# A change to a kernel

A Trainium2 kernel in Tile for eight cores. Each change is traced through the code before it is run; then its result is given, and at the end why.

## The inputs

From the reference program:

~~~python
D_MODEL = 1024
BATCH = 1
SEQ = 512
DEPTH = 2
GRID_W = 64
CTX_LEN = 256
EPS = 1e-6
D_BRANCH = D_MODEL // 2
N_BRANCH = 3
HEAD_DIM = 64
ATT_HEADS = D_BRANCH // HEAD_DIM
ATT_KV_HEADS = ATT_HEADS // 4
WINDOW = 128
ATT_BLOCK = 128
ROPE_BASE = 10000.0
HG_DK = 128
HG_HEADS = D_BRANCH // HG_DK
HG_DV = D_BRANCH // HG_HEADS
HG_CHUNK = 64
MLP_CHUNK = 128
MLP_GROUP_DIM = 128
MLP_GROUPS = D_BRANCH // MLP_GROUP_DIM
D_FF = -(-8 * D_MODEL // (3 * 256)) * 256
IN_SPLITS = (ATT_HEADS * HEAD_DIM, ATT_KV_HEADS * HEAD_DIM, ATT_KV_HEADS * HEAD_DIM,
             D_BRANCH, D_BRANCH, D_BRANCH, D_BRANCH, D_BRANCH,
             D_BRANCH, D_BRANCH, N_BRANCH * D_MODEL)
D_IN = sum(IN_SPLITS)
kernel_name = "hybrid_gated_parallel_dit_block"
_drawn_inputs = setup_float32
def setup_float32(seed: int = 0) -> dict:
    key = jax.random.key(0)
    ks = jax.random.split(key, 24)
    nrm = lambda k, shape, s: jax.random.normal(k, shape, jnp.float32) * s
    D = D_MODEL
    return {
        'x': nrm(ks[0], (BATCH, SEQ, D), 1.0),
        'c': nrm(ks[1], (BATCH, D), 1.0),
        'ctx': nrm(ks[2], (BATCH, CTX_LEN, D), 1.0),
        'c_ctx': nrm(ks[3], (D,), 1.0),
        'w_ada': nrm(ks[4], (DEPTH, D, 6 * D), 0.5 * D ** -0.5),
        'b_ada': nrm(ks[5], (DEPTH, 6 * D), 0.02),
        'norm1_g': 1.0 + nrm(ks[6], (DEPTH, D), 0.02),
        'norm2_g': 1.0 + nrm(ks[7], (DEPTH, D), 0.02),
        'w_in': nrm(ks[8], (DEPTH, D, D_IN), D ** -0.5),
        'attn_sink': nrm(ks[9], (DEPTH, ATT_HEADS), 1.0),
        'hg_lb_logits': nrm(ks[10], (DEPTH, 2, D_BRANCH), 1.0),
        'hg_norm_g': 1.0 + nrm(ks[11], (DEPTH, D_BRANCH), 0.02),
        'mlp_v_norm_g': 1.0 + nrm(ks[12], (DEPTH, D_BRANCH), 0.02),
        'mlp_v_norm_b': nrm(ks[13], (DEPTH, D_BRANCH), 0.02),
        'mlp_ws': nrm(ks[14], (DEPTH, MLP_GROUPS, MLP_CHUNK, MLP_CHUNK), MLP_CHUNK ** -0.5),
        'mlp_bs': 1.0 + nrm(ks[15], (DEPTH, MLP_GROUPS, MLP_CHUNK), 0.02),
        'w_branch': nrm(ks[16], (DEPTH, N_BRANCH, D_BRANCH, D), D_BRANCH ** -0.5),
        'w_out': nrm(ks[17], (DEPTH, D, D), D ** -0.5),
        'w_ffn_gate': nrm(ks[18], (DEPTH, D, D_FF), D ** -0.5),
        'w_ffn_up': nrm(ks[19], (DEPTH, D, D_FF), D ** -0.5),
        'w_ffn_down': nrm(ks[20], (DEPTH, D_FF, D), D_FF ** -0.5),
        'final_norm_g': 1.0 + nrm(ks[21], (D,), 0.02),
    }
def setup_float32(seed=0):
    import zlib
    import numpy as np
    out = dict(_drawn_inputs(seed))
    spreads = {}
    factors = {'ctx': 3.551,
     'norm1_g': 5.764,
     'norm2_g': 6.793,
     'attn_sink': 8.0,
     'hg_lb_logits': 8.0,
     'hg_norm_g': 8.0,
     'mlp_v_norm_g': 8.0,
     'mlp_v_norm_b': 8.0,
     'mlp_bs': 8.0,
     'final_norm_g': 2.743}
    for name, (base, spread) in spreads.items():
        noise = np.random.default_rng([zlib.crc32(name.encode()), seed]).standard_normal(out[name].shape)
        drawn = base * np.exp(spread * noise) if base else spread * noise
        out[name] = __import__('jax').numpy.asarray(drawn.astype(out[name].dtype))
    for name, factor in factors.items():
        out[name] = (out[name] * factor).astype(out[name].dtype)
    return out
def setup_inputs():
    return {k: jnp.asarray(v).astype(jnp.bfloat16) for k, v in setup_float32(0).items()}
~~~

## The kernel

This version passes the check below. Parts that the changes do not touch are left out, as marked.

~~~python
import numpy as np
import ml_dtypes
import concourse.bass as bass
from concourse import mybir
BF = mybir.dt.bfloat16
F32 = mybir.dt.float32
ALU = mybir.AluOpType
ACT = mybir.ActivationFunctionType
AX = mybir.AxisListType
G8 = [list(range(8))]
ALL = ("core_a", "core_b", "hbm")
EPS = 1e-6
# ... lines 13 to 26 left out
def _consts():
    i = np.arange(128)
    I, Pp = i[:, None], i[None, :]
    lev, msk = [], []
# ... lines 31 to 49 left out
        lev.append(np.concatenate(blocks, axis=1))
        msk.append(np.concatenate(masks, axis=1))
    lev = np.stack(lev).astype(ml_dtypes.bfloat16)
# ... lines 53 to 82 left out
    return lev, msk, misc, cs
def kernel(tc, ins, outs):
# ... lines 85 to 97 left out
    with st:
        P1 = st.enter_context(tc.sbuf_pool(name="p1", bufs=1))
# ... lines 100 to 102 left out
        def bank(name, tag, dt=F32):
            return PS.tile([128, 512 if dt == F32 else 1024], dt, name=name, tag=tag, bufs=2)
        def bank2(name):
            return PS.tile([128, 2, 512], F32, name=name, tag="sp", bufs=1)
        def t1(shape, dt, name, **kw):
            return P1.tile(shape, dt, name=name, tag=name, **kw)
        def bc(ap, axis, shape):
            return ap.unsqueeze(axis).to_broadcast(shape)
        def hold(dma, on):
            if on is not None:
                tc.add_manual_dep(dma.ins, on.ins.name, mybir.DependencyInfo(mybir.DependencyClass.Sync, mybir.DependencyReason.DATA),
                                  reason="exchange first")
        mm = nc.tensor.matmul
        V = nc.vector
        A_ = nc.scalar
# ... lines 118 to 121 left out
        set_ln()
        xrow = P1.tile([96, 1024], BF, name="xrow", tag="g_d")
        nc.sync.dma_start(out=xrow[0:64, :], in_=ins["x"][0])
        nc.sync.dma_start(out=xrow[64:96, :], in_=ins["ctx"][0])
        vrow = t1([34, 128], BF, "vrow")
# ... lines 127 to 136 stand in the diff
        ADA = {"a": (0, 0, 2, "wbc", 16), "b": (0, 2048, 4, "SC", 66), "c": (1, 0, 6, "SA", 70)}
        wada = {}
        def load_ada(key, on=None):
            l, c0, nb, tg, _ = ADA[key]
            w = P1.tile([128, 8, nb * 128], BF, name=f"wada{key}", tag=tg)
            v = ins["w_ada"][l].rearrange("(k p) n -> p k n", p=128)
            hold(nc.sync.dma_start(out=w[:], in_=v[:, :, bass.ds(c0 + pid * (nb * 128), nb * 128)]), on)
            wada[key] = w
        load_ada("a")
        brow = P1.tile([1, 772], BF, name="brow", tag="vn")
# ... lines 147 to 149 left out
        def cols(l, dst, off, n, on=None):
            v = ins["w_in"][l].rearrange("(k p) n -> p k n", p=128)
            hold(nc.sync.dma_start(out=dst, in_=v[:, :, bass.ds(off, n)]), on)
        def load_winR(l, on=None):
            wr = P1.tile([128, 8, 384], BF, name=f"winR{l}", tag="winR")
            cols(l, wr[:, :, 256:384], 1280 + d_dir * 512 + d_hd * 128, 128, on)
            cols(l, wr[:, :, 128:256], 2304 + d_hd * 128, 128, on)
            wR[l] = wr
            if l == 1:
                load_winV(l, on)
        def load_winV(l, on=None):
            cols(l, wR[l][:, :, 64:128], 3840 + pid * 64, 64, on)
            cols(l, wR[l][:, :, 0:64], 640 + d_kv * 64, 64, on)
        def load_winA(l, on=None):
            wt = P1.tile([128, 8, 384], BF, name=f"winA{l}", tag="winA")
            cols(l, wt[:, :, 128:256], 768 + d_hd * 128, 128, on)
            if l == 0:
                load_winV(l, on)
            cols(l, wt[:, :, 0:64], pid * 64, 64, on)
            cols(l, wt[:, :, 64:128], 512 + d_kv * 64, 64, on)
            cols(l, wt[:, :, 256:320], 2816 + pid * 64, 64, on)
            cols(l, wt[:, :, 320:384], 3328 + pid * 64, 64, on)
            wA[l] = wt
        def load_winG(l, on=None):
# ... lines 174 to 176 left out
        load_winR(0)
        nc.sync.dma_start(out=wrow[32:36, :], in_=ins["b_ada"][0, bass.ds(2048 + pid * 512, 512)].rearrange("(k p) -> k p", p=128))
        nc.sync.dma_start(out=wrow[36:42, :], in_=ins["b_ada"][1, bass.ds(pid * 768, 768)].rearrange("(k p) -> k p", p=128))
        nc.sync.dma_start(out=wrow[0:16, :], in_=ins["norm2_g"][:].rearrange("l (k p) -> (l k) p", p=128))
        nc.sync.dma_start(out=wrow[16:24, :], in_=ins["hg_norm_g"][:].rearrange("l (k p) -> (l k) p", p=128))
        nc.sync.dma_start(out=wrow[24:32, :], in_=ins["final_norm_g"][:].rearrange("(k p) -> k p", p=128))
        bo = 0
        for (key, n) in (("mlp_bs", 128), ("mlp_v_norm_g", 64), ("mlp_v_norm_b", 64), ("hg_lb_logits", 128), ("attn_sink", 1)):
            for l in range(2):
                src_ = ins[key][l, 0] if key in ("mlp_bs", "hg_lb_logits") else ins[key][l]
# ... lines 187 to 189 left out
        for l in range(2):
            nc.sync.dma_start(out=wsr[:, l, :], in_=ins["mlp_ws"][l, 0])
        wbr = [[None] * 3, [None] * 3]
# ... lines 193 to 215 left out
        def load_wd(l, i, on):
            v = ins["w_ffn_down"][l].rearrange("(r x) n -> x r n", r=8)
            M = 128 if i < 2 else 96
# ... lines 219 to 236 left out
        for h in range(2):
            pt = bank(f"xt{h}", "b1", BF)
# ... lines 239 to 262 left out
        def ada(key):
            l, c0, nb, _, bo_ = ADA[key]
            ps = bank(f"ada{key}", "pt")
            for i in range(nb):
                for k in range(8):
                    mm(ps[:, 2 * i:2 * i + 2], wada[key][:, k, i * 128:(i + 1) * 128], scT[:, k, :], start=(k == 0), stop=(k == 7))
            mine = P1.tile([128, 2 * nb], F32, name=f"adam{key}", tag=f"adam{key}")
            V.tensor_tensor(mine[:].rearrange("p (i w) -> p i w", w=2), ps[:, 0:2 * nb].rearrange("p (i w) -> p i w", w=2),
                            bc(vv(bo_, nb), 2, [128, nb, 2]), ALU.add)
            allv = P1.tile([128, 8, 2 * nb], F32, name=f"adaa{key}", tag=f"adaa{key}")
            collect([([(allv[:], mine[:], "ag")], [allv[:]])], "ada")
            adav[key] = allv[:].rearrange("p r (i w) -> p (r i) w", w=2).rearrange("p (v j) w -> p v j w", j=8)
# ... lines 275 to 280 left out
        def ada_2(key):
# ... lines 282 to 285 left out
            V.scalar_tensor_tensor(A2[:], v[:, o + 2], 1.0, bc(n2g[l], 2, [128, 8, 2]), ALU.add, ALU.mult)
# ... lines 287 to 290 left out
        def warm(n):
            pz = bank("pz", "b1")
            for _ in range(n):
                mm(pz[:], ident, lev[:, 0:512], start=True, stop=True)
        def warm0(n):
            pz = bank("pz", "b1")
            for _ in range(n):
                mm(pz[:, 0:384], ident, misc[:, 256:640], start=True, stop=True)
# ... lines 299 to 305 left out
        def norm_rs(w):
            lo, hi, _ = SEG[w]
            n = hi - lo
            ps = bank("nps", "b1")
            for k in range(8):
                mm(ps[:, 0:n], onesD[:], sqt[w][:, k, :], start=(k == 0), stop=(k == 7))
# ... lines 312 to 314 left out
        def norm_xa(w, A):
# ... lines 316 to 318 left out
            V.tensor_tensor(xa[:], xT[:, :, lo:hi], bc(A[:, :, w], 2, [128, 8, n]), ALU.mult)
# ... lines 320 to 326 left out
        def norm_send(w, xa, B):
# ... lines 328 to 330 left out
            for a in range(0, 8, kn):
                V.tensor_tensor(xa[:, a:a + kn], xa[:, a:a + kn], bc(rst[w][:], 1, [128, kn, n]), ALU.mult)
                V.tensor_tensor(hs[:, a:a + kn], xa[:, a:a + kn], bc(B[:, a:a + kn, w], 2, [128, kn, n]), ALU.add)
# ... lines 334 to 337 left out
        for w in range(2):
            lo, hi, _ = SEG[w]
            n = hi - lo
            norm_rs(w)
            hs = P1.tile([128, 8, n], BF, name=f"hs{w}", tag=f"hs{w}")
# ... lines 343 to 348 stand in the diff
        def vv(off, n):
            return vT[:, off:off + n]
        n1g = [vv(18, 8), vv(26, 8)]
        n2g = [vv(34, 8), vv(42, 8)]
        fng = vv(58, 8)
        cth = t1([128, 16], F32, "cth")
        A_.activation(cth[:], vv(0, 16), ACT.Exp, scale=-1.0)
        V.tensor_scalar(cth[:], cth[:], UMAX, 1.0, ALU.min, ALU.add)
        V.reciprocal(cth[:], cth[:])
# ... lines 358 to 372 stand in the diff
        hT = [hx0, hc0]
        first = None
        def modulate(w, k, eng):
            h_ = hT[w]
            a_, b_ = adaS[0]["A1"][:, k, w:w + 1], adaS[0]["B1"][:, k, w:w + 1]
            if eng == "v":
                return V.tensor_scalar(h_[:, k, :], h_[:, k, :], a_, b_, ALU.mult, ALU.add)
            return A_.activation(h_[:, k, :], h_[:, k, :], ACT.Identity, scale=a_, bias=b_)
# ... lines 381 to 386 left out
        def row_consts():
            for (o, n) in ((0, 512), (512, 256)):
                pb = bank("pbc", "b1")
                mm(pb[:, 0:n], ones1[:], brow[0:1, o:o + n], start=True, stop=True)
                V.tensor_copy(bcs[:, o:o + n], pb[:, 0:n])
        bsb = [bcs[:, 0:128], bcs[:, 128:256]]
        vgb = [bcs[:, 256:320], bcs[:, 320:384]]
        vbb = [bcs[:, 384:448], bcs[:, 448:512]]
        lbl = [bcs[:, 512:640], bcs[:, 640:768]]
        load_winA(0, first)
        lev = t1([128, 1153], BF, "lev")
        hold(nc.sync.dma_start(out=lev[:], in_=lev_d[bass.ds(d_dir, 1)].rearrange("a p n -> p (a n)")), first)
# ... lines 399 to 409 left out
        def lower_bound():
            V.tensor_tensor(lbd[:], lbl[0], lbl[1], ALU.subtract)
            A_.activation(lbd[:], lbd[:], ACT.Exp)
            V.tensor_scalar(lbd[:], lbd[:], UMAX, 1.0, ALU.min, ALU.add)
            V.reciprocal(lbv[:], lbd[:])
            V.tensor_scalar(olb[:], lbv[:], -1.0, 1.0, ALU.mult, ALU.add)
        vslot = [i + d_dir * (1 - 2 * i) for i in range(2)] + [2 + i + d_dir * (3 - 2 * i) for i in range(4)]
        QS = 0.5 * 128 ** -0.5
        def layer(l, hx, hc):
            need = l == 0
            S = adaS[l]
            W = 96 if need else 64
            LO = 0 if need else 2
            wr, wa = wR[l], wA[l]
            segs = SEG if need else SEG[:1]
# ... lines 425 to 428 left out
            kr = P1.tile([128, 6, 128], BF, name="kr", tag="kr")
            nhi = P1.tile([128, 6, 128], BF, name="nhi", tag="nhi")
            mark = {}
            def lhs(tt, k):
                return hc[:, k, 128 * tt:128 * tt + 128] if tt < 2 else hx[:, k, 128 * (tt - 2):128 * (tt - 1)]
            def rowp(tt, tag):
                ps = bank("rowp", tag)
                for t in (tt, tt + 1):
                    o = (t - tt) * 256
                    for k in range(8):
                        i_ = mm(ps[:, o:o + 256], lhs(t, k), wr[:, k, 128:384], start=(k == 0), stop=(k == 7))
                        mark.setdefault("first", i_)
                        if tt < 2:
                            mark.setdefault("ctx", i_)
                pv_ = ps[:].rearrange("p (t n) -> p t n", t=2)
                A_.activation(u[:, tt:tt + 2, :], pv_[:, :, 128:256], ACT.Exp, scale=-1.0)
                V.tensor_copy(rv[:, tt:tt + 2, 128:256], pv_[:, :, 0:128])
            def rowv(a, b, tag):
                ps = bank("rowv", tag)
                for t in range(a, b):
                    o = (t - a) * 128
                    for k in range(8):
                        mm(ps[:, o:o + 128], lhs(t, k), wr[:, k, 0:128], start=(k == 0), stop=(k == 7))
                return lambda: A_.copy(rv[:, a:b, 0:128], ps[:, 0:(b - a) * 128].rearrange("p (t n) -> p t n", n=128))
            def fgate(a, b):
# ... lines 454 to 456 left out
                if l == 1:
                    lu = P1.tile([128, 4, 128], F32, name="lu", tag="scr3", bufs=2)
                    V.tensor_tensor(lu[:, 0:n], u[:, a:b], bc(lbv[:], 1, [128, n, 128]), ALU.mult)
                A_.activation(e1[:, a:b], nl[:, a:b], ACT.Exp, scale=-1.0)
                if l == 1:
                    A_.activation(lu[:, 0:n], lu[:, 0:n], ACT.Ln, bias=1.0)
                    V.tensor_tensor(nl[:, a:b], nl[:, a:b], lu[:, 0:n], ALU.subtract)
                    V.tensor_tensor(e1[:, a:b], e1[:, a:b], bc(olb[:], 1, [128, n, 128]), ALU.mult)
                V.tensor_copy(nhi[:, a:b], nl[:, a:b])
                V.tensor_tensor(kr[:, a:b], u[:, a:b], e1[:, a:b], ALU.mult)
            def projx(w_, ct, tag):
                px = bank("px", tag) if isinstance(tag, str) else tag
                for k in range(8):
                    mm(px[:], w_[:, k, ct * 128:(ct + 1) * 128], hx[:, k, :], start=(k == 0), stop=(k == 7))
                return px
            def projc(w_, ct, tag):
                pc = bank("pc", tag) if isinstance(tag, str) else tag
                for k in range(8):
                    mm(pc[:, 0:256], w_[:, k, ct * 128:(ct + 1) * 128], hc[:, k, :], start=(k == 0), stop=(k == 7))
                return pc
            rowp(2, "pa")
            if need:
# ... lines 479 to 482 left out
            rowp(4, "pt")
            fgate(2, 6)
            rowp(0, "pa")
            qT = P1.tile([128, 768], BF, name="qT", tag="qT")
            tq = P1.tile([128, 768], F32, name="tq", tag="scr3", bufs=2)
            qp = bank2("qp")
            projx(wa, 1, qp[:, 0, :])
            ev_va = rowv(2, 6, "pt")
            if need:
                projc(wa, 1, qp[:, 1, :])
            ev_vb = rowv(0, 2, "pt")
# ... lines 494 to 499 stand in the diff
            def qmul(a, b, h):
                V.scalar_tensor_tensor(qT[:, a:b], tq[:, a:b], 1.0, qp[:, h, 0:b - a], ALU.add, ALU.mult)
            qtanh(256, 768, 0)
            if need:
# ... lines 504 to 506 left out
            if not need:
                load_br(1, mark["ctx"])
                load_winG(1, mark["ctx"])
            stt = P1.tile([128, 12], F32, name="stt", tag="stt")
            sv = stt[:].rearrange("p (t w) -> p t w", w=2)
            cvv = rv[:, :, 64:128]
            sqf = P1.tile([128, 6, 64], F32, name="sqf", tag="scr3", bufs=2)
            A_.activation(sqf[:], cvv, ACT.Square)
            sta = P1.tile([128, 8, 12], F32, name="sta", tag="sta")
            px = projx(wa, 0, "pa")
            xc = P1.tile([128, 512], BF, name="xc", tag="xc")
# ... lines 518 to 529 stand in the diff
                for tt in range(a, b):
                    nc.tensor.transpose(pk[:, (tt - a) * 128:(tt - a + 1) * 128], kr[:, tt, :], ident)
                A_.copy(kT[:, a * 128:b * 128], pk[:, 0:(b - a) * 128])
# ... lines 533 to 560 stand in the diff
            g_src = P1.tile([128, 8, 3, W], BF, name=f"g_src{W}", tag="g_src")
            g_d = P1.tile([128, 8, 3, W], BF, name=f"g_d{W}", tag="g_d")
            o_d = P1.tile([128, 8, W], BF, name=f"o_d{W}", tag="o_d")
            ag_d = P1.tile([128, 9, 2, W], BF, name=f"ag_d{W}", tag="ag_d")
            c_d = P1.tile([128, 9, W], BF, name=f"c_d{W}", tag="c_d")
# ... lines 566 to 570 left out
            GP = nc.gpsimd
            def states():
                for (a, b) in ((2, 6), (0, 2)):
                    kvp = bank("kvp", "pt")
                    for tt in range(a, b):
                        mm(kvp[:, (tt - a) * 128:(tt - a + 1) * 128], ke[:, tt, :], rv[:, tt, 128:256], start=True, stop=True)
                    A_.copy(kvs[:, a:b, :], kvp[:, 0:(b - a) * 128].rearrange("p (t n) -> p t n", n=128))
            def states_rec():
                for i in range(6):
# ... lines 580 to 582 left out
                    if need or i >= 2:
                        GP.tensor_copy(Sin[:, bass.ds(ci, 1), :].rearrange("p a n -> p (a n)"), Sst[:, i, :])
                    if i < 5:
                        V.scalar_tensor_tensor(Sst[:, i + 1, :], Sst[:, i, :], Dt[:, bass.ds(ci, 1)],
                                               kvs[:, bass.ds(ci, 1), :].rearrange("p a n -> p (a n)"), ALU.mult, ALU.add)
            def f_bgcu(c):
                ps = projc(wa, 2, "b1") if c else projx(wa, 2, "b1")
                n, t0, lo, hi = (256, 0, 64, 96) if c else (512, 256, 0, 64)
                A_.copy(cuT[:, t0:t0 + n], ps[:, 0:n])
                A_.activation(tb[:, t0:t0 + n], ps[0:64, 0:n], ACT.Tanh, scale=0.5)
                GP.tensor_tensor(tb[:, t0:t0 + n], tb[:, t0:t0 + n], cuT[0:64, t0:t0 + n], ALU.mult)
                GP.tensor_tensor(ag_src[:, :, 1, lo:hi], tb[:, t0:t0 + n].rearrange("p (s w) -> p s w", s=8),
                                 cuT[0:64, t0:t0 + n].rearrange("p (s w) -> p s w", s=8), ALU.add)
            def f_gate(b, c):
                ps = projc(wG[l], b, "b1") if c else projx(wG[l], b, "b1")
                n, lo, hi = (256, 64, 96) if c else (512, 0, 64)
                A_.activation(g_src[:, :, b, lo:hi], ps[:, 0:n].rearrange("p (s w) -> p s w", s=8), ACT.Tanh, scale=0.5)
            def mlp_norm():
                sm = P1.tile([128, 6, 2], F32, name="sm", tag="sm")
                V.tensor_reduce(sm[:].rearrange("p t w -> p (t w)"), sta[:].rearrange("p r f -> p f r"), AX.X, ALU.add)
                V.tensor_scalar(sm[:], sm[:], 1.0 / 512, None, ALU.mult)
                var = P1.tile([128, 6], F32, name="var", tag="var")
                V.tensor_tensor(var[:], sm[:, :, 0], sm[:, :, 0], ALU.mult)
                V.tensor_tensor(var[:], sm[:, :, 1], var[:], ALU.subtract)
                V.tensor_scalar(var[:], var[:], 0.0, EPS, ALU.max, ALU.add)
                nc.gpsimd.tensor_tensor(var[:], var[:], nhalf[:].to_broadcast([128, 6]), ALU.pow)
                mark["sm"], mark["var"] = sm, var
# ... lines 610 to 624 stand in the diff
                for (a, b, lo, hi) in ((2, 6, 0, 64), (0, 2, 64, 96)) if need else ((2, 6, 0, 64),):
                    n = b - a
                    pm = bank("pm", "pa")
                    for tt in range(a, b):
                        mm(pm[64:128, (tt - a) * 128:(tt - a + 1) * 128], vnb[:, tt, :], wsT[:], start=True, stop=False)
                        mm(pm[64:128, (tt - a) * 128:(tt - a + 1) * 128], ones1[:, 0:64], bsb[l][0:1], start=False, stop=True)
                    post.append(lambda a=a, b=b, lo=lo, hi=hi, n=n, pm=pm: V.tensor_tensor(
# ... lines 632 to 635 left out
            def hg_args(tt):
# ... lines 637 to 639 left out
                qc = qT[:, tt * 128:(tt + 1) * 128]
                kc = kT[:, tt * 128:(tt + 1) * 128]
                for h in range(2):
                    pa = bank("parg", "pa")
                    mark["args"] = mm(pa[:], nhi[:, tt, :], lev[:, 512 * h:512 * h + 512], start=True, stop=True)
                    A_.activation(E[:, 4 * h:4 * h + 4].rearrange("p a n -> p (a n)"), pa[:], ACT.Exp, scale=-1.0)
                    V.tensor_tensor(EQ[:, 4 * h:4 * h + 4], E[:, 4 * h:4 * h + 4], bc(qc, 1, [128, 4, 128]), ALU.mult)
                    m = 4 - h
                    V.tensor_tensor(EK[:, 4 * h:4 * h + m], E[:, 4 * h:4 * h + m], bc(kc, 1, [128, m, 128]), ALU.mult)
                EQs[tt], EKs[tt] = EQ, EK
            def hg_att(tt):
                EQ, EK = EQs[tt], EKs[tt]
                qc = qT[:, tt * 128:(tt + 1) * 128]
                kc = kT[:, tt * 128:(tt + 1) * 128]
                att = P2.tile([128, 8, 128], BF, name="att", tag="att")
                for h in range(2):
                    pt = bank("patt", "pt")
                    for a in range(4 * h, 4 * h + 4):
                        mm(pt[:, (a % 4) * 128:(a % 4 + 1) * 128], EK[:, a, :] if a < 7 else kc, EQ[:, a, :] if a < 7 else qc,
                           start=True, stop=True)
                    V.tensor_tensor(att[:, 4 * h:4 * h + 4].rearrange("p a n -> p (a n)"), pt[:], msk[:, 512 * h:512 * h + 512], ALU.mult)
                atts[tt] = att
            def hg_out(tt):
                att, EQ = atts[tt], EQs[tt]
                po = bank("po", "b1")
                for a in range(8):
                    mm(po[:, 0:128], rv[:, tt, 128:256], att[:, a, :], start=(a == 0), stop=False)
                mm(po[:, 0:128], Sin[:, tt, :], EQ[:, 7, :], start=False, stop=True)
                d_, s_ = (o_src[:, 4 * tt:4 * tt + 4, 64:96], 4) if tt < 2 else (o_src[:, 2 * (tt - 2):2 * (tt - 2) + 2, 0:64], 2)
                return lambda: A_.activation(d_, po[:, 0:128].rearrange("p (s w) -> p s w", s=s_), ACT.Copy, scale=QS)
            Pms, PTs = {}, {}
            def locs_of(qi):
                j = qi - 2
                return [t for t in (j - 1, j, j + 1) if 0 <= t < 4] if qi >= 2 else []
            def at_score(qi):
                j = qi - 2
                locs = locs_of(qi)
                qa = aq[:, j * 128:(j + 1) * 128] if qi >= 2 else qkc[0:64, qi * 128:(qi + 1) * 128]
                nk = len(locs) + 2
                sp = bank2("sp")
                sf = sp[:].rearrange("p a n -> p (a n)")
                if locs:
# ... lines 682 to 684 left out
                    mm(sf[:, 0:nl_], qa, ak[:, locs[0] * 128:locs[0] * 128 + nl_], start=True, stop=not (ml or mr), skip_group_check=True)
                    if ml:
                        mm(sf[:, 0:128], ident, mleft, start=False, stop=not mr, skip_group_check=True)
                    if mr:
                        mm(sf[:, nl_ - 128:nl_], ident, mright, start=False, stop=True, skip_group_check=True)
                c0 = len(locs) * 128
                for u_ in range(2):
                    mm(sf[:, c0 + 128 * u_:c0 + 128 * u_ + 128], qa, akc[:, 128 * u_:128 * u_ + 128], start=True, stop=True)
                nkk = nk * 128
                mm(sf[:, nkk:nkk + 1], ones1[:], sink8[:, l:l + 1], start=True, stop=True)
                mx = P2.tile([128, 1], F32, name="mx", tag="mx")
                V.tensor_reduce(mx[:], sf[:, 0:nkk + 1], AX.X, ALU.max)
                nb = P2.tile([128, 1], F32, name="nb", tag="nb")
# ... lines 698 to 707 stand in the diff
            def at_tr(qi):
                nk = len(locs_of(qi)) + 2
                pp = bank("pp", "b1", BF)
                for a in range(nk):
                    nc.tensor.transpose(pp[:, a * 128:(a + 1) * 128], Pms[qi][:, a * 128:(a + 1) * 128], ident)
                PT = P2.tile([128, 640], BF, name="PT", tag="PT")
                A_.copy(PT[:, 0:nk * 128], pp[:, 0:nk * 128])
                PTs[qi] = PT
            def at_out(qi):
                j = qi - 2
                tiles = [t + 2 for t in locs_of(qi)] + [0, 1]
                nk = len(tiles)
                po = bank("pao", "b1")
                for a, t in enumerate(tiles):
                    mm(po[0:64, 0:128], rv[:, t, 0:64], PTs[qi][:, a * 128:(a + 1) * 128], start=(a == 0), stop=(a == nk - 1))
                d_, s_ = (ag_src[:, 4 * qi:4 * qi + 4, 0, 64:96], 4) if qi < 2 else (ag_src[:, 2 * j:2 * j + 2, 0, 0:64], 2)
                return lambda: A_.copy(d_, po[0:64, 0:128].rearrange("p (s w) -> p s w", s=s_))
# ... lines 725 to 737 stand in the diff
            pw = bank("pw", "b1", BF)
            nc.tensor.transpose(pw[:, 0:128], wsr[:, l, :], ident)
            wsT = P1.tile([128, 128], BF, name="wsT", tag="wsT")
            V.tensor_copy(wsT[:], pw[:, 0:128])
            if need:
                load_br(0, mark["args"])
                load_brc(0, mark["args"])
                load_wg(0, mark["args"])
            else:
                load_brc(1, mark["args"])
                load_wo(1, mark["args"])
            for i, tt in enumerate(order):
                last = i == len(order) - 1
                if i == 1 and not need:
                    load_wg(1, mark["args"])
                if i == 2:
                    if need:
# ... lines 755 to 764 stand in the diff
                    at_score(order[i + 1])
# ... lines 766 to 794 stand in the diff
                    ada_2("b")
            warm(4)
            collect([
                ([(g_d[:].rearrange("p r b w -> p r (b w)"), g_src[:].rearrange("p r b w -> p r (b w)"), "a2a")], [g_d[:]]),
                ([(ag_d[0:64, 1:9].rearrange("p r b w -> p r (b w)"), ag_src[:].rearrange("p r b w -> p r (b w)"), "a2a"),
# ... lines 800 to 804 left out
            os_ = P1.tile([128, 4, W], F32, name=f"os{W}", tag="kr")
# ... lines 806 to 812 left out
            def ro_pre(w):
                lo, hi, _ = SEG[w]
                n = hi - lo
                V.tensor_tensor(bgh[:, :, lo:hi], ag_d[:].rearrange("p r b w -> p r b w")[:, 1:9:2, 1, lo:hi],
                                bc(hgh[:, l, :], 2, [128, 4, n]), ALU.mult)
            def ro_sum(w):
                lo, hi, _ = SEG[w]
                V.tensor_tensor(os_[:, :, lo:hi], odv[:, :, 0, lo:hi], odv[:, :, 1, lo:hi], ALU.add)
                V.tensor_tensor(osq[:, :, lo:hi], os_[:, :, lo:hi], os_[:, :, lo:hi], ALU.mult)
                V.tensor_tensor(os_[:, :, lo:hi], os_[:, :, lo:hi], bgh[:, :, lo:hi], ALU.mult)
            def ro_rs(w):
                lo, hi, _ = SEG[w]
                n = hi - lo
                ph = bank("ph", "b1")
                phv = ph[:, 0:4 * n].rearrange("p (h w) -> p h w", h=4)
                for h in range(4):
                    mm(phv[:, h], onesH[:], osq[:, h, lo:hi], start=True, stop=True)
                A_.activation(orr[:, :, lo:hi], phv, ACT.Ln, bias=epsT[:])
                A_.activation(orr[:, :, lo:hi], orr[:, :, lo:hi], ACT.Exp, scale=-0.5)
# ... lines 832 to 835 left out
            def mg_ac(w, j0, jn, tag):
                lo, hi, _ = SEG[w]
                n = hi - lo
                if w not in gms:
                    gms[w] = P1.tile([128, 2, 8, n], BF, name=f"gm{w}", tag=("nl", "ke")[w])
                gm = gms[w]
                py = bank("pac", tag)
                pyv = py[:, 0:2 * jn * n].rearrange("p (b j w) -> p b j w", b=2, j=jn)
                for j in range(j0, j0 + jn):
# ... lines 845 to 851 stand in the diff
                    V.tensor_tensor(gm[:, 0, j0:j0 + jn], gm[:, 0, j0:j0 + jn], gm[:, 1, j0:j0 + jn], ALU.add)
                return evac
            def mg_b(w, tags):
                lo, hi, _ = SEG[w]
# ... lines 856 to 858 left out
                for t_, tg in enumerate(tags):
                    a, b = t_ * jn, t_ * jn + jn
                    py = bank("pyb", tg)
                    pyv = py[:, 0:jn * n].rearrange("p (j w) -> p j w", j=jn)
                    for j in range(a, b):
                        for kk in range(4):
                            mm(pyv[:, j - a], wbr[l][1][:, kk, j * 128:(j + 1) * 128], bT[:, kk, lo:hi], start=(kk == 0), stop=(kk == 3))
                    V.scalar_tensor_tensor(gm[:, 1, a:b], gdv[:, 1, a:b, lo:hi], 1.0, pyv, ALU.add, ALU.mult)
                    V.tensor_tensor(mT[:, a:b, lo:hi], gm[:, 0, a:b], gm[:, 1, a:b], ALU.add)
            def resid(w, views, g):
                lo, hi, _ = SEG[w]
                n = hi - lo
                for (j0, jn, pv_) in views:
                    tmp = P1.tile([128, 8, n], F32, name=f"rt{w}", tag="scr3", bufs=2)
                    V.tensor_tensor(tmp[:, j0:j0 + jn], pv_, bc(g[:, j0:j0 + jn, w], 2, [128, jn, n]), ALU.mult)
                    V.tensor_tensor(xT[:, j0:j0 + jn, lo:hi], xT[:, j0:j0 + jn, lo:hi], tmp[:, j0:j0 + jn], ALU.add)
            def outp(w, nk, pick, g, tags, mid=None):
# ... lines 876 to 878 left out
                for t_, tg in enumerate(tags):
                    p1_ = bank("pwo", tg)
                    v_ = p1_[:, 0:jn * n].rearrange("p (j w) -> p j w", j=jn)
                    for j in range(t_ * jn, t_ * jn + jn):
                        for k in range(nk):
                            lw, rh = pick(j, k)
                            mm(v_[:, j - t_ * jn], lw, rh, start=(k == 0), stop=(k == nk - 1))
# ... lines 886 to 888 left out
            def outp_parts(w, parts, pick, g, tags):
                n = SEG[w][1] - SEG[w][0]
                jn = 8 // len(tags)
                vs = [bank("pwo", tg)[:, 0:jn * n].rearrange("p (j w) -> p j w", j=jn) for tg in tags]
                for pi, (a, b) in enumerate(parts):
                    for t_ in range(len(tags)):
                        for j in range(t_ * jn, t_ * jn + jn):
                            for k in range(a, b):
                                lw, rh = pick(j, k)
                                mm(vs[t_][:, j - t_ * jn], lw, rh, start=(pi == 0 and j == t_ * jn and k == a),
                                   stop=(pi == len(parts) - 1 and k == b - 1), skip_group_check=True)
                        if pi == len(parts) - 1:
                            resid(w, [(t_ * jn, jn, vs[t_])], g)
            def wout(w):
# ... lines 903 to 908 stand in the diff
            ro_rs(0)
            ev1 = mg_ac(0, 4, 4, "pt")
            ev0()
            ro_b(0)
            ev2 = mg_ac(1, 0, 8, "pa") if need else None
            ev1()
            if need:
                ro_sum(1)
            mg_b(0, ("pa", "b1"))
            if need:
# ... lines 919 to 923 left out
            if need:
                mg_b(1, ("b1",))
# ... lines 926 to 929 left out
            if need:
# ... lines 931 to 935 left out
            warm(4 if need else 20)
            set_et()
            fds = []
            ffirst = None
            for (lo, hi, w) in segs:
                n = hi - lo
                N = 8 * n
                hsrc = hx2 if w == 0 else hc2
                f_src = P1.tile([128, 8, 3, n], BF, name=f"f_src{w}", tag=("u", "nhi")[w])
                f_d = P1.tile([128, 8, 2, n], BF, name=f"f_d{w}", tag=("e1", "nlo")[w])
                f_e = P1.tile([128, 8, n], BF, name=f"f_e{w}", tag=("os_e0", "os_e1")[w])
                for i in range(3):
                    M = 128 if i < 2 else 96
                    pg = bank("pg", "pa")
                    pu = bank("pu", "pt")
                    for (pp_, gu) in ((pg, 0), (pu, 1)):
                        for k in range(8):
                            i_ = mm(pp_[0:M, 0:N], wg[l][:, k, gu, i * 128:i * 128 + M], hsrc[:, k, :], start=(k == 0), stop=(k == 7))
                            if ffirst is None and (gu == 1 or not need):
# ... lines 955 to 963 stand in the diff
                    V.tensor_tensor(f_src[0:M, :, i, :], th[0:M, 0:N].rearrange("p (s w) -> p s w", s=8),
                                    pu[0:M, 0:N].rearrange("p (s w) -> p s w", s=8), ALU.mult)
                s01 = (f_d[:, :, 0:2, :].rearrange("p r b w -> p r (b w)"), f_src[:, :, 0:2, :].rearrange("p r b w -> p r (b w)"), "a2a")
                s2 = (f_e[0:96], f_src[0:96, :, 2, :], "a2a")
                if need:
# ... lines 969 to 971 left out
                fds.append((f_d, f_e))
                if need and w == 0:
# ... lines 974 to 977 left out
            def down(w, mid=None):
                def pick(j, n):
                    i, r = n // 8, n % 8
                    M = 128 if i < 2 else 96
                    return wd[l][i][0:M, r, j * 128:(j + 1) * 128], (fds[w][0][0:M, r, i, :] if i < 2 else fds[w][1][0:M, r, :])
                outp(w, 24, pick, S["g2"], (("b1", "b1"), ("pa", "pt"))[w], mid) if need else outp_parts(w, ((0, 16), (16, 24)), pick, S["g2"], ("b1", "b1"))
            down(0)
            if not need:
# ... lines 986 to 990 left out
            def mid():
                norm_rs(0)
                res.append(norm_send(0, xa, S1["B1"]))
# ... lines 994 to 1005 left out
        V.tensor_tensor(xa[:], xT[:, :, 0:64], bc(fng, 2, [128, 8, 64]), ALU.mult)
# ... lines 1007 to 1009 left out
        for h in range(2):
            V.tensor_tensor(fo[:, 4 * h:4 * h + 4], xa[:, 4 * h:4 * h + 4], bc(rst[0][:], 1, [128, 4, 64]), ALU.mult)
            pf = bank("pf", "b1", BF)
# ... lines 1013 to 1024 left out
~~~

## The check

Each version is built for the chip and then run in the instruction-level simulator with its race detector on. The run must end, and the outputs must be finite and agree with the reference within bounds. A version can fail by a data race, a semaphore race, a deadlock, NaN or inf, wrong values, a read of memory that it has not written, or a refusal by the build. The simulator fills memory that was never written with NaN and refuses most reads of bytes that still belong to an earlier tile. Tile gives a tile its slot at its first write; tiles of one tag take their slots in the order in which the code first writes them, while other ready work may be reordered; a deadlock over slots is found when the kernel is built.

## Change 1, to the kernel above

~~~diff
--- before.py
+++ after.py
@@ -127,10 +127,10 @@
         wrow = t1([42, 128], BF, "wrow")
         misc = t1([128, 640], BF, "misc")
         A_.dma_start(out=misc[:, 256:640], in_=misc_d[:, 256:640])
-        A_.dma_start(out=vrow[0:8, :], in_=ins["c"][0].rearrange("(k p) -> k p", p=128))
-        A_.dma_start(out=vrow[8:16, :], in_=ins["c_ctx"][:].rearrange("(k p) -> k p", p=128))
+        A_.dma_start(out=vrow[18:34, :], in_=ins["norm1_g"][:].rearrange("l (k p) -> (l k) p", p=128))
         A_.dma_start(out=vrow[16:18, :], in_=ins["b_ada"][0, bass.ds(pid * 256, 256)].rearrange("(k p) -> k p", p=128))
-        A_.dma_start(out=vrow[18:34, :], in_=ins["norm1_g"][:].rearrange("l (k p) -> (l k) p", p=128))
+        nc.sync.dma_start(out=vrow[0:8, :], in_=ins["c"][0].rearrange("(k p) -> k p", p=128))
+        nc.sync.dma_start(out=vrow[8:16, :], in_=ins["c_ctx"][:].rearrange("(k p) -> k p", p=128))
         ident = misc[:, 256:384]
         mleft = misc[:, 384:512]
         mright = misc[:, 512:640]
@@ -343,6 +343,7 @@
             V.tensor_tensor(hs[:], xT[:, :, lo:hi], bc(rst[w][:], 1, [128, 8, n]), ALU.mult)
             hraw.append(hs)
         vT = t1([128, 76], F32, "vT")
+        warm0(2)
         pv = bank("pv", "pt", BF)
         nc.tensor.transpose(pv[:, 0:34], vrow[:], ident[0:34, 0:34])
         V.tensor_copy(vT[:, 0:34], pv[:, 0:34])
@@ -358,15 +359,15 @@
         scT = t1([128, 8, 2], BF, "scT")
         V.tensor_tensor(scT[:].rearrange("p k w -> p w k"), cth[:].rearrange("p (w k) -> p w k", w=2),
                         vv(0, 16).rearrange("p (w k) -> p w k", w=2), ALU.mult)
-        warm0(8)
+        warm0(3)
         ada("a")
-        warm0(13)
+        warm0(9)
         hx0 = gather(0, hraw[0])
         hc0 = gather(1, hraw[1])
         ada_1("a")
         hgh = t1([128, 2, 4], F32, "hgh")
         def late_vectors():
-            pv = bank("pv", "pt", BF)
+            pv = bank("pv", "b1", BF)
             nc.tensor.transpose(pv[:, 0:42], wrow[:], ident[0:42, 0:42])
             V.tensor_copy(vT[:, 34:76], pv[:, 0:42])
             V.tensor_scalar(hgh[:].rearrange("p l h -> p (l h)"), vv(50, 8), 0.5, None, ALU.mult)
@@ -494,6 +495,9 @@
             if need:
                 V.tensor_scalar(sink8[:], brow[0:1, 768:770], 8.0, None, ALU.mult)
             fgate(0, 2)
+            if need:
+                row_consts()
+                late_vectors()
             set_et()
             def qtanh(a, b, h):
                 A_.activation(tq[:, a:b], qp[:, h, 0:b - a], ACT.Tanh, scale=0.5)
@@ -518,12 +522,12 @@
             xs = P1.tile([128, 512], BF, name="xs", tag="xs")
             V.tensor_tensor(xc[:], px[:], cs[:, 0:512], ALU.mult)
             V.tensor_tensor(xs[:], px[:], cs[:, 512:1024], ALU.mult)
+            qmul(256, 768, 0)
+            if need:
+                qmul(0, 256, 1)
             V.tensor_reduce(sv[:, :, 0], cvv, AX.X, ALU.add)
             V.tensor_reduce(sv[:, :, 1], sqf[:], AX.X, ALU.add)
             collect([([(sta[:], stt[:], "ag")], [sta[:]])], "stat")
-            qmul(256, 768, 0)
-            if need:
-                qmul(0, 256, 1)
             kT = P1.tile([128, 768], BF, name="kT", tag="kT")
             for (a, b) in ((2, 6), (0, 2)) if need else ((2, 6),):
                 pk = bank("pk", "b1", BF)
@@ -533,28 +537,27 @@
             pc = projc(wa, 0, "pt")
             qkc = P1.tile([128, 256], BF, name="qkc", tag="qkc")
             A_.copy(qkc[:], pc[:, 0:256])
-            pe_ = bank2("pend")
-            mm(pe_[:, 0, :], lev[:, 1024:1152], nhi[:, 2:6, :], start=True, stop=True)
-            mm(pe_[:, 1, 0:256], lev[:, 1024:1152], nhi[:, 0:2, :], start=True, stop=True)
-            for tt in range(6):
-                mm(pe_[:, 1, 256 + tt:257 + tt], nhi[:, tt, :], lev[:, 1152:1153], start=True, stop=True)
-            ke = P1.tile([128, 6, 128], BF, name="ke", tag="ke")
-            A_.activation(ke[:, 2:6, :], pe_[:, 0, :].rearrange("p (t n) -> p t n", t=4), ACT.Exp, scale=-1.0)
-            A_.activation(ke[:, 0:2, :], pe_[:, 1, 0:256].rearrange("p (t n) -> p t n", t=2), ACT.Exp, scale=-1.0)
-            Dt = P1.tile([128, 6], F32, name="Dt", tag="Dt")
-            A_.activation(Dt[:], pe_[:, 1, 256:262], ACT.Exp, scale=-1.0)
-            V.tensor_tensor(ke[:], ke[:], kr[:], ALU.mult)
             aq = P1.tile([64, 512], BF, name="aq", tag="aq")
             ak = P1.tile([64, 512], BF, name="ak", tag="ak")
             akc = P1.tile([64, 256], BF, name="akc", tag="akc")
-            for dst, o, tg in ((aq, 0, "b1"), (ak, 128, "pa")):
+            for dst, o, tg in ((aq, 0, "b1"), (ak, 128, "pt")):
                 pr = bank("pr", tg)
                 mm(pr[0:64, :], misc[:, o:o + 64], xc[:], start=True, stop=False)
                 mm(pr[0:64, :], misc[:, o + 64:o + 128], xs[:], start=False, stop=True)
                 A_.copy(dst[:], pr[0:64, :])
-            pr = bank("pr", "pt")
+            pr = bank("pr", "b1")
             mm(pr[0:64, 0:256], misc[:, 128:192], qkc[:], start=True, stop=True)
             A_.copy(akc[:], pr[0:64, 0:256])
+            pe0, pe1 = bank("pend", "pa"), bank("pend", "pt")
+            mm(pe0[:], lev[:, 1024:1152], nhi[:, 2:6, :], start=True, stop=True)
+            mm(pe1[:, 0:256], lev[:, 1024:1152], nhi[:, 0:2, :], start=True, stop=True)
+            for tt in range(6):
+                mm(pe1[:, 256 + tt:257 + tt], nhi[:, tt, :], lev[:, 1152:1153], start=True, stop=True)
+            ke = P1.tile([128, 6, 128], BF, name="ke", tag="ke")
+            A_.activation(ke[:, 2:6, :], pe0[:].rearrange("p (t n) -> p t n", t=4), ACT.Exp, scale=-1.0)
+            A_.activation(ke[:, 0:2, :], pe1[:, 0:256].rearrange("p (t n) -> p t n", t=2), ACT.Exp, scale=-1.0)
+            Dt = P1.tile([128, 6], F32, name="Dt", tag="Dt")
+            A_.activation(Dt[:], pe1[:, 256:262], ACT.Exp, scale=-1.0)
             ag_src = P1.tile([64, 8, 2, W], BF, name=f"ag_src{W}", tag="ag_src")
             c_src = P1.tile([128, 8, W], BF, name=f"c_src{W}", tag="c_src")
             o_src = P1.tile([128, 8, W], BF, name=f"o_src{W}", tag="o_src")
@@ -610,15 +613,15 @@
             def mlp_norm2():
                 sm, var = mark["sm"], mark["var"]
                 vn = P1.tile([128, 6, 64], F32, name="vn", tag="vn")
-                V.tensor_tensor(vn[:], cvv, bc(sm[:, :, 0], 2, [128, 6, 64]), ALU.subtract)
+                GP.tensor_tensor(vn[:], cvv, bc(sm[:, :, 0], 2, [128, 6, 64]), ALU.subtract)
                 vb = P1.tile([128, 6, 64], BF, name="vb", tag="vb")
-                V.tensor_tensor(vb[:], vn[:], bc(var[:], 2, [128, 6, 64]), ALU.mult)
+                GP.tensor_tensor(vb[:], vn[:], bc(var[:], 2, [128, 6, 64]), ALU.mult)
                 mark["vn"] = vb
             def mlp_norm3():
                 vn = mark["vn"]
-                V.tensor_tensor(vn[:], vn[:], bc(vgb[l], 1, [128, 6, 64]), ALU.mult)
+                GP.tensor_tensor(vn[:], vn[:], bc(vgb[l], 1, [128, 6, 64]), ALU.mult)
                 vnb = P1.tile([128, 6, 64], BF, name="vnb", tag="vnb")
-                V.tensor_tensor(vnb[:], vn[:], bc(vbb[l], 1, [128, 6, 64]), ALU.add)
+                GP.tensor_tensor(vnb[:], vn[:], bc(vbb[l], 1, [128, 6, 64]), ALU.add)
                 mark["vnb"] = vnb
             def mlp_out():
                 vnb = mark["vnb"]
@@ -698,10 +701,12 @@
                 V.tensor_scalar(nb[:], mx[:], -0.125, None, ALU.mult)
                 Pm = P2.tile([128, 642], BF, name="Pm", tag="Pm")
                 den = P2.tile([128, 1], F32, name="den", tag="den")
+                Pms[qi] = (Pm, den, nkk, sf, nb)
+            def at_exp(qi):
+                Pm, den, nkk, sf, nb = Pms[qi]
                 A_.activation(Pm[:, 0:nkk + 1], sf[:, 0:nkk + 1], ACT.Exp, bias=nb[:], scale=0.125, accum_out=den[:])
-                Pms[qi] = (Pm, den, nkk)
             def at_norm(qi):
-                Pm, den, nkk = Pms[qi]
+                Pm, den, nkk = Pms[qi][0:3]
                 V.reciprocal(den[:], den[:])
                 V.tensor_scalar(Pm[:, 0:nkk], Pm[:, 0:nkk], den[:], None, ALU.mult)
                 Pms[qi] = Pm
@@ -725,13 +730,15 @@
             if need:
                 F1 = {0: lambda: f_bgcu(0), 1: lambda: f_gate(0, 0), 2: lambda: f_gate(1, 0), 3: lambda: f_gate(2, 0), 4: lambda: f_gate(0, 1),
                       5: lambda: (f_gate(1, 1), f_gate(2, 1))}
-                F2 = {0: lambda: f_bgcu(1), 1: lambda: (late_vectors(), ada("b"), ada("c"), row_consts())}
+                F2 = {0: lambda: f_bgcu(1), 1: lambda: (ada("b"), ada("c"))}
                 order = (2, 3, 4, 5, 0, 1)
             else:
                 F1 = {0: lambda: f_bgcu(0), 1: lambda: f_gate(0, 0), 2: lambda: f_gate(1, 0), 3: lambda: f_gate(2, 0)}
                 F2 = {}
                 order = (2, 3, 4, 5)
             at_score(order[0])
+            V.tensor_tensor(ke[:], ke[:], kr[:], ALU.mult)
+            at_exp(order[0])
             at_norm(order[0])
             hg_args(order[0])
             states()
@@ -755,10 +762,10 @@
                         load_wo(0, mark["args"])
                     load_wd(l, 0, mark["args"])
                 F1[i]()
+                hg_att(tt)
+                at_tr(tt)
                 if i == 3:
                     mlp_out()
-                hg_att(tt)
-                at_tr(tt)
                 if last:
                     set_ln()
                 else:
@@ -766,29 +773,25 @@
                 for p_ in post:
                     p_()
                 post.clear()
-                if last:
-                    at_out(tt)()
-                    hg_out(tt)()
-                else:
-                    evs = [at_out(tt)]
-                    if i == 1:
-                        evs.append(hg_out(order[0]))
-                        for e_ in evs:
-                            e_()
-                        evs = []
-                    if i > 0:
-                        evs.append(hg_out(tt))
+                at_out(tt)()
+                evs = []
+                if i == 1:
+                    evs.append(hg_out(order[0]))
+                if i > 0:
+                    evs.append(hg_out(tt))
+                if not last:
+                    at_exp(order[i + 1])
+                for e_ in evs:
+                    e_()
+                if not last:
                     at_norm(order[i + 1])
                     hg_args(order[i + 1])
-                    for e_ in evs:
-                        e_()
                 if i == 0:
                     states_rec()
                 if i in F2:
                     F2[i]()
-                if i == 1:
+                if i == 0:
                     mlp_norm()
-                if i == 2:
                     mlp_norm2()
                     mlp_norm3()
                 if need and i == 4:
@@ -845,7 +848,8 @@
                     for b in range(2):
                         for kk in range(4):
                             rhs = (ag_d[:, 2 * kk + 1, 0, lo:hi], c_d[:, 2 * kk + 1, lo:hi])[b]
-                            mm(pyv[:, b, j - j0], wbr[l][2 * b][:, kk, j * 128:(j + 1) * 128], rhs, start=(kk == 0), stop=(kk == 3))
+                            i_ = mm(pyv[:, b, j - j0], wbr[l][2 * b][:, kk, j * 128:(j + 1) * 128], rhs, start=(kk == 0), stop=(kk == 3))
+                            mark.setdefault("pac", i_)
                 def evac():
                     V.scalar_tensor_tensor(gm[:, 0, j0:j0 + jn], gdv[:, 0, j0:j0 + jn, lo:hi], 1.0, pyv[:, 0], ALU.add, ALU.mult)
                     V.scalar_tensor_tensor(gm[:, 1, j0:j0 + jn], gdv[:, 2, j0:j0 + jn, lo:hi], 1.0, pyv[:, 1], ALU.add, ALU.mult)
@@ -903,6 +907,9 @@
                 lo, hi, _ = SEG[w]
                 outp(w, 8, lambda j, k: (wo[l][:, k, j * 128:(j + 1) * 128], mT[:, k, lo:hi]), S["g1"], (("pt", "pt"), ("b1",))[w])
             ev0 = mg_ac(0, 0, 4, "pt")
+            if need:
+                load_winR(1, mark["pac"])
+                load_winA(1, mark["pac"])
             for w in range(len(segs)):
                 ro_pre(w)
             ro_sum(0)
@@ -955,9 +962,6 @@
                                 ffirst = i_
                                 load_wd(l, 1, ffirst)
                                 load_wd(l, 2, ffirst)
-                                if need:
-                                    load_winR(1, ffirst)
-                                    load_winA(1, ffirst)
                     th = P2.tile([128, 512], F32, name="th", tag="E")
                     A_.activation(th[0:M, 0:N], pg[0:M, 0:N], ACT.Tanh, scale=0.5)
                     V.scalar_tensor_tensor(th[0:M, 0:N], th[0:M, 0:N], 1.0, pg[0:M, 0:N], ALU.add, ALU.mult)
~~~

### Trace

1. Hunks in order.
 - 127: `vrow` loads change queue and order. Rows 0:8 and 8:16 go to `nc.sync`, rows 18:34 come first on ACT.
 - 343: `warm0(2)` is added (tag `b1`).
 - 358: warm counts change. `late_vectors` takes its bank from `b1` instead of `pt`.
 - 494: `row_consts()` and `late_vectors()` are called after `fgate(0, 2)` in layer 0.
 - 518: `qmul` moves above the two reduces and the `stat` exchange.
 - 533: the `pend` matmuls leave `sp` for one `pa` and one `pt` bank and come after the rope matmuls. The `ke` multiply is taken out. `ak` uses `pt`, `akc` uses `b1`.
 - 610: four norm operations move from VectorE to GpSimd.
 - 698: `at_exp` is split from `at_score`.
 - 725: F2[1] is shortened, and the `ke` multiply reappears after the first score.
 - 755 and 766: `mlp_out` goes after `at_tr`, the evacuations are reordered, and the norm runs at i == 0.
 - 845, 903, 955: layer 1's `winR`/`winA` loads are held on the first `pac` matmul instead of `ffirst`.

2. `vrow` has 34 rows. The pieces are 0:8, 8:16, 16:18 and 18:34, which are disjoint and complete. The transpose reads `vrow[:]`, so Tile waits for all four loads. Queue choice carries no ordering here. `warm0(2)` reads `misc[:, 256:640]`, which the first ACT load writes, and its `pz` bank has no reader to block it.

3. Are the vectors ready at the new call? `late_vectors` transposes `wrow[:]`. The printed loads give rows 0:16, 16:24, 24:32, 32:36 and 36:42, all 42. The output is `pv[:, 0:42]` in bf16 from a bf16 input, in a bank of 1024 bf16, which is 2 KiB. Its columns 34:76 of `vT` are read by `vv(bo_, nb)` for keys b and c (66 and 70) in F2[1], by `ada_2` and by `ro_pre`. All of these come after `fgate(0, 2)` in the code. The names `row_consts` and `late_vectors` belong to the enclosing function and are bound before `layer` is called.

4. `brow` shares tag `vn` with the norm tile. Does the norm's earlier position hand that slot away before `brow` is read? `vn` is first written in `mlp_norm2`, now at i == 0. The printed readers of `brow` are `V.tensor_scalar(sink8[:], brow[0:1, 768:770]...` and the two matmuls of `row_consts`, columns 0:512 and 512:768. Had `row_consts` stayed in F2[1], i == 1, it would have read a replaced tile. It now stands after `fgate(0, 2)`, ahead of the whole loop. The same move makes `bcs` available to `mlp_norm3`: `vgb` is 256:384 and `vbb` is 384:512, both inside the first copy.

5. `qmul` reads `tq` and `qp`. `qtanh(256, 768, 0)` precedes it; the ctx `qtanh` would lie in lines 504 to 506, which are left out, and `qmul(0, 256, 1)` used the same `tq` before. Tag `scr3` with two slots: layer 0 writes `tq`, then `sqf`. Layer 1 writes `lu`, `lu`, `tq`, `sqf`. Each `lu` is done after its subtract, so `tq` takes the first slot and `sqf` the second. Nothing waits backward.

6. `pend` banks. The `pa` sequence is `px`, then `pe0`, with `px` read by the `xc` and `xs` multiplies. The `pt` sequence is `pc` (copied to `qkc`), `pr` for `ak` (copied), then `pe1`. Tag `b1` goes `pk`, `pk`, `pr` (aq), `pr` (akc), each copied next. Two slots suffice.
   `pe1` receives 0:256 and then six single columns 256 to 261, all `start=True, stop=True`. The Trainium skill's PSUM page says a first matmul clears bits over the whole bank and not the data. As no group here adds a second matmul, nothing is lost. `Dt` reads 256:262, all written.

7. `ke` after the exponentials is multiplied by `kr` following `at_score(order[0])`, ahead of `states()`, the reader. `os_` takes tag `kr` only after the loop. In the score, `sp` is first written after `qp`'s last `qmul`, which is earlier in VectorE's order, so no cycle forms.

8. `at_exp`: does a score tile survive until it? In trip i, `at_score(order[i+1])` is followed in the same trip by `at_exp(order[i+1])`; the next `at_score` is in trip i+1. So the single `sp` slot alternates write, read. `nb`, `Pm` and `den` likewise have one user at a time: `at_tr(tt)` reads the old `Pm` before the new `at_exp` writes one. The P2 buffer count is left out, but one slot would serve for this chain.
   The tuple has five entries, `at_norm` takes `[0:3]`, then stores `Pm`, which `at_tr` indexes. The order for the first tile is score, exp, norm.

9. Loop by hand, layer 0, order (2, 3, 4, 5, 0, 1).
 - Trip 0: `at_out(2)()` takes a `b1` bank and is copied. `evs` is empty. `at_exp(3)`, `at_norm(3)`, `hg_args(3)`, `states_rec`, `f_bgcu(1)`, then the norm.
 - Trip 1: `at_out(3)()` is copied, then `hg_out(2)` and `hg_out(3)` take two `b1` banks while `at_exp(4)` stands ahead of their evacuations on ACT. Can that lock? The second `po` needs the slot that the `pao` copy frees, and that copy is earlier on ACT. `at_exp(4)` needs the score matmuls, earlier on PE, and `nb`. It needs no `b1` bank. Then both are evacuated before the next `b1` request in F2[1].
 - Trip 3: `hg_att`, `at_tr`, `mlp_out` takes two `pa` banks, and `post` reads them before `hg_args(0)` asks for `pa`.
 - Trip 5: `at_out(1)()`, `hg_out(1)` evacuated, no exp. The count of `hg_out` is six: tiles 2 and 3 in trip 1, then one each. Layer 1 gives four by the same count.

10. `hg_out` reads `Sin` in trip 1, written by `states_rec` at the end of trip 0. `EQ` of tile 2 is still held while tile 3's exists, and `hg_args(4)` follows `hg_out(2)`. That demand equals the previous one.

11. GpSimd norm operands: `vn`, `cvv` (a view of `rv`), `sm`, `vb`, `var`, `vgb`, `vbb` and `vnb` are SBUF pool tiles; the pool of `bcs` is in left-out lines. The PSUM page bars GpSimd only from PSUM, and `bcs` is fed by a copy out of it, as its use suggests. Each operation uses the same partitions for input and output, so the GPSIMD page's warning about one Q7 core reading another's partitions is not met, and Tile adds waits anyway. `GP` is bound before any call. In `mlp_norm3`, `vn` names the tile `vb`; in-place multiply at identical offsets is elementwise. In layer 0 the exchanges of `ada("b")` and `ada("c")` come later in the code, and the wait for `sta`, whose reader is the reduce on VectorE ahead of these GpSimd operations, is for the `stat` exchange issued before the loop.

12. `vnb` is written in trip 0 and read by `mlp_out` in trip 3; no other user of its tag is printed.

13. Early loads. Are layer 0's weights still wanted when `load_winR(1, mark["pac"])` overwrites them? `wr` is read by `rowp` and `rowv`, early in the layer. `wa` is last read by `f_bgcu(1)` in F2[0]; the gates read `wG`. All precede `mg_ac`. `mark["pac"]` is set inside `mg_ac(0, 0, 4, "pt")`, called on the previous line, and `mark` is new per layer. `wR[1]` is stored before `load_winV(1)` uses it. The held DMA waits on a matmul already traced, whose `ag_d` input comes from an exchange earlier in the code and whose weights come from `load_br`, called earlier too. Whether another tile borrows tags `winR` or `winA` is in left-out lines; no printed line does so.

14. Weighing: no printed line yields a fault. The riskiest new access is `mlp_norm2` writing `vn` over `brow`'s slot at i == 0, together with `mlp_norm3` reading `vgb`. The `row_consts()` call after `fgate(0, 2)` closes both. Second is the early overwrite of `winR` and `winA`, closed by F2[0] holding the last read. The forecast is a pass, with the remaining doubt on the unseen tags.

Verdict before the run: it passes the check (chance of passing: 85 in 100).

### Result

The version passed the check.

## Why change 1 passed

A near version deadlocked:

~~~text
concourse.bass_interp.DeadlockException: Deadlock detected!
Tile pv_457 (needed by I-458, InstMatmult from kernel.py::371) is waiting for a slot of tag 'pt' of pool 'ps' (bufs=2); all of that tag's slots are held by rowv_393, rowv_434.
If the tiles on a line above must be live at the same time, raise bufs= for their tag or give some of them another tag.
Core 0, ins I-459, InstTensorCopy from kernel.py::372 deadlocked waiting for instruction I-458, InstMatmult from kernel.py::371 to complete in instruction I-459
Core 0, ins I-460, InstTensorScalarPtr from kernel.py::373 deadlocked waiting for instruction I-459, InstTensorCopy from kernel.py::372 to complete in instruction I-460
[cut]
~~~

From that version to this one:

~~~diff
--- before.py
+++ after.py
@@ -368,5 +368,5 @@
         hgh = t1([128, 2, 4], F32, "hgh")
         def late_vectors():
-            pv = bank("pv", "pt", BF)
+            pv = bank("pv", "b1", BF)
             nc.tensor.transpose(pv[:, 0:42], wrow[:], ident[0:42, 0:42])
             V.tensor_copy(vT[:, 34:76], pv[:, 0:42])
@@ -494,8 +494,9 @@
             ev_vb = rowv(0, 2, "pt")
             if need:
+                V.tensor_scalar(sink8[:], brow[0:1, 768:770], 8.0, None, ALU.mult)
+            fgate(0, 2)
+            if need:
                 row_consts()
                 late_vectors()
-                V.tensor_scalar(sink8[:], brow[0:1, 768:770], 8.0, None, ALU.mult)
-            fgate(0, 2)
             set_et()
             def qtanh(a, b, h):
~~~

Two changes keep it clear of this deadlock: `late_vectors` now takes `pv = bank("pv", "b1", BF)`, and its call stands behind `fgate(0, 2)`. The easiest place to break was its new call after `fgate(0, 2)`. At that point `ev_va = rowv(2, 6, "pt")` and `ev_vb = rowv(0, 2, "pt")` have filled both slots of tag `pt` (`bufs=2`). `rowv` only returns its evacuation as a lambda, and neither lambda is called in the printed lines before `late_vectors()`; their calls are left out.

The near version made the call right behind `ev_vb`, ahead of `fgate(0, 2)`, with the same two tiles unread, and asked for a third `pt` tile. Its message names this: `pv_457` waits for a slot of `pt`, "all of that tag's slots are held by rowv_393, rowv_434". The transpose I-458 could not start, so the copy I-459 and the scaling I-460 waited too. What kept the two evacuations from running is not shown; likely they stand behind instructions that wait on this chain.

In `b1`, `row_consts` evacuates each `pbc` with a `V.tensor_copy` at once, so `pv` finds a slot. The deciding rule comes from the message: tiles of one tag that are live together need a slot each.

Placing the calls behind `fgate(0, 2)` frees no `pt` slot ahead of them in the printed code, but `fgate(0, 2)`, whose `ACT.Ln` stands ahead of the two evacuations on ACT, then no longer waits behind the copy of `late_vectors` on VectorE. The previous kernel also used `pt` for this tile, but called `late_vectors` in the loop, at `F2[1]`.

On a chip. No chip run of this version is shown, and a pass in the simulator leaves that open.

The trace in hindsight. The forecast was right, but no step counted the `pt` slots at the new `late_vectors()` call. Step 3 checked the readiness of its data and the size of its bank, not the two held `rowv` tiles; step 1 merely listed the change to `b1`.

Step 9, "before the next `b1` request in F2[1]", is false: `F2[1]` runs `ada("b")` and `ada("c")`, which take `pt`; the next printed `b1` request is `f_gate(1, 0)` in trip 2.

Step 4, "it would have read a replaced tile": likely false. By the message a tile awaiting its reader holds its slot, so `vn` would have had to wait for `row_consts`, and would have deadlocked only if that call in turn waited on `vn` (not run).

Step 6, "`pk`, `pk`", fits layer 0 alone; layer 1 has one.

Step 3 lists `ro_pre` among the readers of `vT`, which is false: it reads `hgh`, which `late_vectors` fills from `vT`.

Steps 5, 8, 11 and 13 left doubts on unprinted lines; the pass settles them for the simulator.

To carry over. When a call is moved to between a PSUM producer and its deferred evacuation, count which tiles of each tag are still unread there, and check that the moved code asks for a tag with a free slot.
